# A change to a kernel

A Trainium2 kernel in raw Bass. Each change is traced through the code before it is run; then its result is given, and at the end why.

## The inputs

From the reference program:

~~~python
D_MODEL = 1024
BATCH = 1
SEQ = 256
DEPTH = 2
GDN_HEADS = D_MODEL // 256
GDN_DK = 128
GDN_DV = 128
GDN_CONV = 4
GDN_CHUNK = 64
MOBA_HEADS = D_MODEL // 128
MOBA_DH = 64
MOBA_BLOCK = 256
MOBA_TOPK = 3
MOBA_QCHUNK = 32
ROPE_DIMS = MOBA_DH // 4
ROPE_THETA = 500000.0
GDN_QK_W = GDN_HEADS * GDN_DK
GDN_V_W = GDN_HEADS * GDN_DV
MOBA_W = MOBA_HEADS * MOBA_DH
D_MIX = GDN_V_W + MOBA_W
IN_SPLITS = (GDN_QK_W, GDN_QK_W, GDN_V_W, GDN_HEADS, GDN_HEADS, GDN_V_W, MOBA_W, MOBA_W, MOBA_W)
N_IN = sum(IN_SPLITS)
D_FF = 256 * ((8 * D_MODEL // 3 + 255) // 256)
FFN_CONV = 3
DEEPNORM_ALPHA = (2 * DEPTH) ** 0.25
DEEPNORM_BETA = (8 * DEPTH) ** -0.25
LN_EPS = 1e-5
NORM_EPS = 1e-6
DEPTH_2 = 1
HEAD_DIM = 64
N_DIFF_HEADS = D_MODEL // 2 // (2 * HEAD_DIM)
DIFF_WIDTH = N_DIFF_HEADS * 2 * HEAD_DIM
N_DIL_HEADS = D_MODEL // 2 // HEAD_DIM
DIL_WIDTH = N_DIL_HEADS * HEAD_DIM
MIX_WIDTH = DIFF_WIDTH + DIL_WIDTH
DIL_PATTERNS = ((128, 1), (512, 4), (2048, 16))
def setup_inputs(seed=0):
    out = dict(first_inputs(seed))
    for name, value in second_inputs(seed + 1).items():
        if name != "x":
            out[name + "_2"] = value
    return out
def setup_inputs(seed=0):
    import zlib
    import numpy as np
    out = dict(_drawn_inputs(seed))
    spreads = {}
    factors = {'gdn_norm_g': 5.669,
     'ffn_conv_b': 5.227,
     'norm1_g_2': 2.776,
     'lam_q2_2': 5.885,
     'lam_k2_2': 4.862,
     'subln_g_2': 4.244,
     'norm2_g_2': 3.745,
     'norm_f_g_2': 2.871}
    for name, (base, spread) in spreads.items():
        noise = np.random.default_rng([zlib.crc32(name.encode()), seed]).standard_normal(out[name].shape)
        drawn = base * np.exp(spread * noise) if base else spread * noise
        out[name] = __import__('jax').numpy.asarray(drawn.astype(out[name].dtype))
    for name, factor in factors.items():
        out[name] = (out[name] * factor).astype(out[name].dtype)
    return out
~~~

## The kernel

This version passes the check below. Parts that the changes do not touch are left out, as marked.

~~~python
import numpy as np
from contextlib import ExitStack
import concourse.bass as bass
from concourse import mybir
F32 = mybir.dt.float32
U32 = mybir.dt.uint32
ACT = mybir.ActivationFunctionType
ALU = mybir.AluOpType
AX = mybir.AxisListType
P = 128
S = 256
T = S // P
D = 1024
KT = D // P
DEPTH = 2
H = 4
DK = 128
CHUNK = 64
FF = 2816
FT = FF // P
TAPS, FTAPS = 4, 3
ROPE_HALF, ROPE_THETA, DH = 8, 500000.0, 64
NE, CAP = 16, 32
BUCKETS, BIAS_HEADS = 32, 12
ALPHA = (2 * DEPTH) ** 0.25
LN_EPS, NORM_EPS, SUBLN_EPS = 1e-5, 1e-6, 1e-5
LAMBDA_INIT = 0.2
NEG = -1e30
RING = 4
SBUF_FLOATS = 53200
SLOT = 4096
OFF = {"q": 0, "k": 512, "v": 1024, "ab": 1536, "z": 1544, "qb": 2056, "kb": 2568, "vb": 3080}
UNITS_IN = ["q", "k", "v", "ab", "z", "qb", "kb", "vb"]
U_OUT, U_UP, U_DOWN = 8, 10, 21
DOWN_TILES = [4, 3, 3, 3, 3, 3, 3]
UNITS = 28
ROW_UNITS = 2 + len(DOWN_TILES)
UNITS_IN_2 = [0, 512, 1024, 1536, 2048, 2560]
GU_RING, D_RING = 4, 11
HALF = FF // 2
HT = HALF // P
PIECES = [(0, 512), (512, 512), (1024, 384)]
IN_BANKS = (0, 1, 4, 5, 0, 1, 6, 7, 4, 5)
UP_BANKS = (0, 1, 4, 5)
SECOND_BANKS = (0, 1, 4, 5, 0, 1, 4, 5, 4, 5, 4, 5)
SECOND_BANKS_AFTER = {4: 1, 5: 2, 6: 3, 7: 4, 8: 7, 9: 8, 10: 9, 11: 10}
AHEAD = 3
O_BANKS = (6, 1)
XE_BANKS, FIRST = (3, 4, 6, 7), 4 * CAP
ROWS_BANKS = (2, 3, 6, 7)
H2_BANKS = (0, 1, 4, 5)
HID_BANKS, OUT_BANKS = (3, 4, 6), (6, 7, 3, 4)
def constants():
# ... lines 54 to 82 left out
    parts["tok_col"] = np.concatenate([i, i + P], 1)
    own = (np.arange(NE)[:, None] == (np.arange(NE * CAP) // CAP)[None, :]) * 1.0
    parts["own"] = np.concatenate([own, np.zeros((P - NE, NE * CAP))])
    at, cols = {}, 0
    for name, a in parts.items():
# ... lines 88 to 90 left out
def bias_tables():
    rel = np.arange(-(S - 1), S + 1)
    n = np.abs(rel)
    half, exact = BUCKETS // 2, BUCKETS // 4
    nf = np.maximum(n, 1).astype(np.float32)
    large = exact + (np.log(nf / np.float32(exact)) / np.float32(np.log(1024 / exact)) * np.float32(half - exact)).astype(np.int32)
    bucket = np.where(rel > 0, half, 0) + np.where(n < exact, n, np.minimum(large, half - 1))
    count = (n <= 64) * 1 + (rel % 4 == 0) * 1 + (rel % 16 == 0) * 1
    table = np.zeros((BUCKETS + 1, 2 * S), np.float32)
    table[bucket, np.arange(2 * S)] = 1.0
    table[BUCKETS] = np.where(count > 0, np.log(np.maximum(count, 1)), NEG)
    takes = np.zeros((1, BIAS_HEADS), np.float32)
    takes[0, H:] = 1.0
    return table, takes
PER = dict(
    x_rows=4, rows_t0=2, x0_transposed=2, x0_copied=2, x1_transposed=4, x1_copied=4, conv_in=64, small_in=48,
    ln1_in=32, ln2_in=32, conv_transposed=1, conv_weights=1, projected=14, last_tap=6, convolved=6, channels_silu=6,
    projection_read=8, gate_logits=1, gate_inputs=1, gate_exps=1, decay_logs=1, squares=4, norm_sums=1,
# ... lines 109 to 116 left out
def build(nc, a, out, scratch, CAT):
    ctx = ExitStack()
    with ctx:
        free = SBUF_FLOATS
        arena = ctx.enter_context(nc.sbuf_tensor("arena", [P, free], F32))
        ps = [ctx.enter_context(nc.psum_tensor(f"bank{i}", [P, 512], F32)) for i in range(8)]
        sems = {}
        def sem(name):
            if name not in sems:
                sems[name] = ctx.enter_context(nc.semaphore(name))
            return sems[name]
        def at(l, name, k):
            return l * PER[name] + k
        class Region:
            def __init__(self, lo, hi):
                self.at, self.hi = lo, hi
            def take(self, *dims):
                n = int(np.prod(dims))
                assert self.at + n <= self.hi, (dims, self.at, n, self.hi)
                v = arena[:, self.at:self.at + n]
                self.at += n
                if len(dims) == 2:
                    v = v.rearrange("p (x y) -> p x y", y=dims[1])
                if len(dims) == 3:
                    v = v.rearrange("p (x y z) -> p x y z", y=dims[1], z=dims[2])
                if len(dims) == 4:
                    v = v.rearrange("p (x y z w) -> p x y z w", y=dims[1], z=dims[2], w=dims[3])
                return v
        NC = sum(n for _, n in CAT.values())
        keep = Region(0, free)
        const = keep.take(NC)
        table = lambda name: const[:, CAT[name][0]:CAT[name][0] + CAT[name][1]]
        ident, ones = table("ident"), table("ones")
        ln_eps, norm_eps, subln_eps = (table("eps")[:, i:i + 1] for i in range(3))
# ... lines 151 to 157 left out
        ring_at = keep.at
        ring = keep.take(RING, SLOT)
        after_ring = keep.at
        gate_up_ring = Region(ring_at, free).take(GU_RING, 2, FF)
        down_region = Region(ring_at + GU_RING * 2 * FF, free)
        down_ring = down_region.take(D_RING, D)
        after_experts_ring = down_region.at
        def slot(u, n=None):
            v = ring[:, u % RING, :]
            return v if n is None else v.rearrange("p (k n) -> p k n", n=n)
        layer_scratch = Region(after_ring, free)
        ln_g, ln_b = layer_scratch.take(D), layer_scratch.take(D)
# ... lines 170 to 178 left out
        def tiny(*dims):
            n = int(np.prod(dims))
            v = small[:, tiny_at[0]:tiny_at[0] + n]
            tiny_at[0] += n
            assert tiny_at[0] <= 240
            return v if len(dims) == 1 else v.rearrange("p (x y) -> p x y", y=dims[1])
# ... lines 185 to 222 left out
        probs_t_2 = second_attention.take(2, 4, S)
        bias12 = Region(after_experts_ring + T * D + D, free).take(BIAS_HEADS, 3 * P)
        diff_out = second_attention.take(T, 512)
        bias_scratch = Region(max(c_end, a_end), free)
        distance_bias, bucket_table, bucket_bias = bias_scratch.take(2 * S), bias_scratch.take(2 * S), bias_scratch.take(BIAS_HEADS)
        mix_flat = mixT.rearrange("p x y -> p (x y)")
        expert_gate = mix_flat[:, 0:HALF]
# ... lines 230 to 235 left out
        def second_tiny(*dims):
            n = int(np.prod(dims))
            v = c_tiny[:, second_tiny_at[0]:second_tiny_at[0] + n]
            second_tiny_at[0] += n
            assert second_tiny_at[0] <= 320
            return v if len(dims) == 1 else v.rearrange("p (x y) -> p x y", y=dims[1])
        router_w = second_tiny(KT, NE)
        topidx = second_tiny(CAP)[0:NE, :].bitcast(U32)
        sum_sq, inv_rms = second_tiny(T), second_tiny(T)
        neg_lambda = second_tiny(1)
        subln_gain = Region(second_attention.at, after_experts_ring).take(P)
        lambda_vectors = Region(second_attention.at + P, after_experts_ring).take(4, DH)
        lambda_parts = Region(second_attention.at + P + 256, after_experts_ring).take(8)
        router, rmax, rsum = second_tiny(T, NE), second_tiny(T), second_tiny(T)
        affT = one_hot.rearrange("p x y -> p (x y)")[0:NE, 0:S]
        affW = one_hot.rearrange("p x y -> p (x y)")[0:NE, S:2 * S]
        topv = chosen_x_t.rearrange("p x y -> p (x y)")[0:NE, 0:CAP]
        topf = chosen_x_t.rearrange("p x y -> p (x y)")[0:NE, 64:64 + CAP]
        spread = chosen_x_t.rearrange("p x y -> p (x y)")[0:NE, 512:1024]
        rep = chosen_x_t.rearrange("p x y -> p (x y)")[0:NE, 1024:1280]
        places, affinity = second_tiny(NE), second_tiny(NE)
        block = ctx.enter_context(nc.Block())
        @block.sync
        def _(sp):
            sp.dma_start(bucket_table[0:BUCKETS + 1, :], a["bias_table"]).then_inc(sem("bias_in"), 16)
            sp.dma_start(bucket_bias[0:BUCKETS, :], a["rel_bias_2"]).then_inc(sem("bias_in"), 16)
            sp.dma_start(bucket_bias[BUCKETS:BUCKETS + 1, :], a["takes"]).then_inc(sem("bias_in"), 16)
            sp.dma_start(x, a["x"][0].rearrange("(t p) n -> p t n", p=P)).then_inc(sem("x_in"), 16)
            sp.dma_start(const[:, 0:2 * P + 4], a["consts"][:, 0:2 * P + 4]).then_inc(sem("ident_in"), 16)
            sp.sem_inc(sem("rows_used"), ROW_UNITS)
            def used(l, u):
                if u in (0, 1, 2):
                    return "projected", at(l, "projected", 2 * (u + 1))
                if u == 3:
                    return "gate_logits", at(l, "gate_logits", 1)
                if u < U_OUT:
                    return "projected", at(l, "projected", 2 * u)
                if U_UP <= u < U_DOWN:
                    return "up_product", at(l, "up_product", 2 * (u - U_UP + 1))
                return "rows_used", (l + 1) * ROW_UNITS + (u - U_OUT + 1 if u < U_UP else u - U_DOWN + 3)
            def stream(l, u, halves, before=None):
                name, value = before or (used(l, u - RING) if u >= RING else used(l - 1, UNITS + u - RING))
                sp.wait_ge(sem(name), value)
                for to_, from_ in halves:
                    sp.dma_start(to_, from_).then_inc(sem(f"slot_in{u % RING}"), 16)
            def columns(w, l, c, n, u):
                v = w[bass.ds(l, 1), :, c:c + n].rearrange("o (k p) n -> p (o k) n", p=P)
                s = slot(u, 512)[:, :, 0:n]
                return [(s[:, 0:4], v[:, 0:4]), (s[:, 4:8], v[:, 4:8])]
            def rows(w, l, k0, n, u):
                v = w[bass.ds(l, 1), k0 * P:(k0 + n) * P, :].rearrange("o (k p) n -> p (o k) n", p=P)
                s = slot(u, 1024)
                h = n // 2
                return [(s[:, 0:h], v[:, 0:h]), (s[:, h:n], v[:, h:n])]
            def bcast(w, l, n):
                return w[bass.ds(l, 1), :].broadcast_to([P, n])
            with sp.Fori(0, DEPTH) as l:
                for u, name in enumerate(UNITS_IN):
                    stream(l, u, columns(a["w_in"], l, OFF[name], 8 if name == "ab" else 512, u))
                    if u == RING - 1:
                        sp.wait_ge(sem("x_rows"), at(l, "x_rows", 2))
                        c = a["gdn_conv_w"][bass.ds(l, 1)].rearrange("o j (t p) -> (o j t) p", p=P)
                        sp.dma_start(conv_rows[0:48, 0, :], c).then_inc(sem("conv_in"), 16)
                        f = a["ffn_conv_w"][bass.ds(l, 1)].rearrange("o j (t p) -> (o j t) p", p=P)
                        sp.dma_start(conv_rows[0:88, 1, :], f[0:88, :]).then_inc(sem("conv_in"), 16)
                        sp.dma_start(conv_rows[0:44, 2, :], f[88:132, :]).then_inc(sem("conv_in"), 8 * 2)
                        sp.dma_start(conv_rows[44:88, 2, :], a["ffn_conv_b"][bass.ds(l, 1)].rearrange("o (t p) -> (o t) p", p=P)).then_inc(sem("conv_in"), 16)
                        sp.dma_start(dt_bias, bcast(a["gdn_dt_bias"], l, H)).then_inc(sem("small_in"), 16)
                        sp.dma_start(a_log, bcast(a["gdn_a_log"], l, H)).then_inc(sem("small_in"), 16)
                        sp.dma_start(norm_gain, bcast(a["gdn_norm_g"], l, P)).then_inc(sem("small_in"), 16)
                        sp.dma_start(ln_g, bcast(a["ln1_g"], l, D)).then_inc(sem("ln1_in"), 16)
                        sp.dma_start(ln_b, bcast(a["ln1_b"], l, D)).then_inc(sem("ln1_in"), 16)
                for i in range(2):
                    stream(l, U_OUT + i, rows(a["w_out"], l, 4 * i, 4, U_OUT + i))
                for i in range(11):
                    u = U_UP + i
                    s = slot(u, 512)
                    g_ = a["w_up"][bass.ds(l, 1), :, 256 * i:256 * i + 256].rearrange("o (k p) n -> p (o k) n", p=P)
                    v_ = a["w_up"][bass.ds(l, 1), :, FF + 256 * i:FF + 256 * i + 256].rearrange("o (k p) n -> p (o k) n", p=P)
                    stream(l, u, [(s[:, :, 0:256], g_), (s[:, :, 256:512], v_)])
                    if i == RING - 1:
                        sp.wait_ge(sem("x_rows"), at(l, "x_rows", 4))
                        sp.dma_start(ln_g, bcast(a["ln2_g"], l, D)).then_inc(sem("ln2_in"), 16)
                        sp.dma_start(ln_b, bcast(a["ln2_b"], l, D)).then_inc(sem("ln2_in"), 16)
# ... lines 320 to 323 left out
            for u, c in enumerate(UNITS_IN_2):
                stream(DEPTH, u, columns(a["w_in_2"], 0, c, 512, u), ("projected_2", 2 * (u - RING + 1)) if u >= RING else None)
            for i in range(2):
                stream(DEPTH, 6 + i, rows(a["w_out_2"], 0, 4 * (1 - i), 4, 6 + i), ("projected_2", 2 * (3 + i)))
            sp.sem_inc(sem("gate_up_free"), GU_RING)
            sp.sem_inc(sem("down_free"), D_RING)
            def gate_up(e, k):
                for n, w in enumerate(("w_gate_2", "w_up_2")):
                    sp.dma_start(gate_up_ring[:, k % GU_RING, n, :], a[w][0, bass.ds(e, 1), k * P:(k + 1) * P, :].rearrange("o p n -> (o p) n")
                                 ).then_inc(sem(f"gu_in{k % GU_RING}"), 16)
            def down(e, k):
                sp.dma_start(down_ring[:, k % D_RING, :], a["w_down_2"][0, bass.ds(e, 1), k * P:(k + 1) * P, :].rearrange("o p n -> (o p) n")
                             ).then_inc(sem(f"d_in{k % D_RING}"), 16)
            sp.wait_ge(sem("projected_2"), 12)
# ... lines 338 to 340 left out
            for k in range(D_RING):
                down(0, k)
            sp.wait_ge(sem("rows_used"), (DEPTH + 1) * ROW_UNITS + 2)
            gate_up(0, 1)
            gate_up(0, 2)
            def stream_gate_up(e, ks):
                for k in ks:
                    sp.wait_ge(sem("gate_up_free"), e * KT + k + 1)
                    gate_up(e, k)
            def stream_down(e, ks):
                for k in ks:
                    sp.wait_ge(sem("down_free"), e * FT + k + 1)
                    down(e, k)
            stream_gate_up(0, range(GU_RING, KT))
            stream_gate_up(1, range(0, 2))
            stream_down(0, range(D_RING, FT))
            stream_gate_up(1, range(2, KT))
            stream_down(1, range(FT))
            with sp.Fori(2, NE) as e:
                stream_gate_up(e, range(KT))
                stream_down(e, range(FT))
            for t in range(T):
                sp.wait_ge(sem("final_rows"), t + 1)
                sp.dma_start(out[0, t * P:(t + 1) * P, :], x[:, t, :]).then_inc(sem("stored"), 16)
            sp.wait_ge(sem("stored"), 16 * T)
        @block.gpsimd
        def _(pool):
            pool.wait_ge(sem("slot_in1"), 32)
            pool.dma_start(const[:, 2 * P + 4:NC], a["consts"][:, 2 * P + 4:NC]).then_inc(sem("const_in"), 16)
            pool.wait_ge(sem("bias_copied"), 1)
            pool.wait_ge(sem("key_products"), 1)
            pool.dma_start(scratch.rearrange("h (p n) -> h p n", p=P), distance_bias[0:BIAS_HEADS, :].unsqueeze(1).broadcast_to([BIAS_HEADS, P, 2 * S])).then_inc(sem("bias_out"), 16)
            with pool.Fori(0, DEPTH) as l:
                pool.wait_ge(sem("projection_read"), at(l, "projection_read", 2))
                pool.wait_ge(sem("small_in"), l * 48 + 48)
                for t in range(T):
                    zz = z_gate[:, t, :].rearrange("p (h n) -> p h n", n=P)
                    last = nc.gpsimd.tensor_tensor(zz, zz, norm_gain.unsqueeze(1).broadcast_to([P, H, P]), ALU.mult)
                last.then_inc(sem("z_gated"), 1)
                pool.wait_ge(sem("key_products"), at(l, "key_products", 3))
                pool.wait_ge(sem("query_decays"), at(l, "query_decays", 1))
                for t in range(T):
                    qq = qkv[:, 0:4, t * P:(t + 1) * P]
                    last = nc.gpsimd.tensor_tensor(qq, qq, query_decay[:, 4 * t:4 * t + 4, :], ALU.mult)
                last.then_inc(sem("queries_decayed"), 1)
                pool.wait_ge(sem("q_swapped_read"), at(l, "q_swapped_read", 1))
                qo = qkv[:, 4:8, :]
                nc.gpsimd.tensor_tensor(qo, qo, table("sin").unsqueeze(1).broadcast_to([P, 4, S]), ALU.mult)
                nc.gpsimd.tensor_tensor(att_q, att_q, table("cos").unsqueeze(1).broadcast_to([P, 4, S]), ALU.mult)
                pool.drain()
                nc.gpsimd.tensor_tensor(att_q, att_q, qo, ALU.add).then_inc(sem("q_rotated"), 1)
            pool.wait_ge(sem("rows_used"), DEPTH * ROW_UNITS + 2)
            pool.dma_start(gain, a["norm1_g_2"].broadcast_to([P, D])).then_inc(sem("gain_in1"), 16)
            pool.wait_ge(sem("bias_out"), 16)
            for h in range(BIAS_HEADS):
                v = scratch[h:h + 1, P - 1:P - 1 + P * (2 * S - 1)].rearrange("o (p n) -> (o p) n", p=P)[:, 0:3 * P]
                pool.dma_start(bias12[:, h, :], v).then_inc(sem("bias_back"), 16)
            pool.dma_start(subln_gain, a["subln_g_2"].broadcast_to([P, P])).then_inc(sem("second_small_in"), 16)
            for n, name in enumerate(("lam_q1_2", "lam_k1_2", "lam_q2_2", "lam_k2_2")):
                pool.dma_start(lambda_vectors[:, n, :], a[name].broadcast_to([P, DH])).then_inc(sem("second_small_in"), 16)
            pool.dma_start(router_w, a["w_router_2"][0].rearrange("(k p) e -> p k e", p=P)).then_inc(sem("second_small_in"), 16)
            pool.wait_ge(sem("h1_rows"), T)
            pool.dma_start(gain, a["norm2_g_2"].broadcast_to([P, D])).then_inc(sem("gain_in2"), 16)
            pool.wait_ge(sem("h2_rows"), T)
            pool.dma_start(gain, a["norm_f_g_2"].broadcast_to([P, D])).then_inc(sem("gain_in3"), 16)
        LAYER_PAIRS = [("causal", n) for n in range(4)]
        SECOND_PAIRS = [("diff", n) for n in range(4)] + [("dil", n) for n in range(4)]
        SC, TR, PV = ((2, 3), (4, 5)), (6, 7), (0, 1)
        def attention_operands(kind):
            if kind == "causal":
                return att_q, att_k, att_v, att_scores, att_probs_t
            return (qaT, kaT, va, scores_2, probs_t_2) if kind == "diff" else (qdT, kdT, vd, scores_2, probs_t_2)
        def keys(kind, t):
            return P if kind == "causal" and t == 0 else S
        def score_banks(kind, i):
            return SC[0] if kind == "diff" else SC[i % 2]
        def out_read(l, pairs, pi):
            kind = pairs[pi][0]
            done = sum(1 for k_, _ in pairs[:pi + 1] if k_ == kind)
            return (sem("diff_read"), done) if kind == "diff" else (sem("attended_read"), at(l, "attended_read", done))
        @block.tensor
        def _(pe):
            mm, tr = nc.tensor.matmul, nc.tensor.transpose
            def unit_in(l, u):
                pe.wait_ge(sem(f"slot_in{u % RING}"), l * (UNITS // RING * 32) + 32 * (u // RING + 1))
            def transpose_x(src, t, done):
                for kh in range(2):
                    for k in range(4):
                        last = tr(ps[4 + 2 * t + kh][:, k * P:(k + 1) * P], src[:, t, (4 * kh + k) * P:(4 * kh + k + 1) * P], ident)
                    if t or kh:
                        last.then_inc(sem(done), 1)
            def second_tile(l, n):
                pe.wait_ge(sem("x_rows"), at(l, "x_rows", 2 * n + 2))
                transpose_x(x, 1, "x1_transposed")
                pe.wait_ge(sem("x1_copied"), at(l, "x1_copied", 2 * n + 2))
            def channels(u, j0, bank, t=None, step=1, half=None):
                w = slot(u, 512)
                lo, n = (0, S) if t is None else (t * P, P)
                for j in range(2) if half is None else (half,):
                    c = (j0 + j * step) * P
                    for k in range(KT):
                        last = mm(ps[bank][:, j * S + lo:j * S + lo + n], w[:, k, c:c + P], xT[:, k, lo:lo + n], start=(k == 0), stop=(k == KT - 1))
                return last
            def tokens(u, t, bank, half=None):
                w = slot(u, 512)
                for k in range(KT) if half is None else range(KT // 2 * half, KT // 2 * (half + 1)):
                    last = mm(ps[bank][:, :], xT[:, k, t * P:(t + 1) * P], w[:, k, :], start=(k == 0), stop=(k == KT - 1))
                return last
            def rows_product(l, lhsT, u0, tiles, ready, between=None, k_first=0):
                split = len(tiles) - 2
                done, K = 0, sum(tiles)
                def products(u, k0, t):
                    w = slot(u0 + u, 1024)
                    for kk in range(tiles[u]):
                        if t == 0:
                            ready(k0 + kk)
                        for nh in range(2):
                            last = mm(ps[ROWS_BANKS[2 * t + nh]][:, :], lhsT[:, (k0 + kk + k_first) % K, t * P:(t + 1) * P], w[:, kk, nh * 512:(nh + 1) * 512],
                                      start=(k0 + kk == 0), stop=(k0 + kk == K - 1))
                    return last
# ... lines 461 to 478 left out
            def attention(l, pairs, at_step={}):
                n = 2 * len(pairs)
                switch = 2 * sum(1 for kind, _ in pairs if kind == "diff")
                for i in range(n + 4):
# ... lines 483 to 495 left out
                    if 2 <= i < n + 2:
                        b = i - 2
                        kind, pr = pairs[b // 2]
                        E = attention_operands(kind)[3]
# ... lines 500 to 506 left out
                    if i >= 5 and i % 2 == 1:
# ... lines 508 to 510 left out
                        pe.wait_ge(sem("probs_copied"), at(l, "probs_copied", 2 * pi + 2))
                        if pi >= 2:
                            pe.wait_ge(*out_read(l, pairs, pi - 2))
                        bank = ps[PV[pi % 2]]
                        if kind == "diff":
                            for t in range(T):
                                for kt in range(T):
                                    last = mm(bank[:, t * P:(t + 1) * P], PT[:, pi % 2, kt, t * P:(t + 1) * P],
                                              v[:, kt, pr * P:(pr + 1) * P], start=(kt == 0), stop=(kt == T - 1))
                        else:
                            for m in range(2):
                                for kt in range(T):
                                    q0 = kt * P if kind == "causal" else 0
                                    last = mm(bank[64 * m:64 * m + 64, q0:S], v[:, kt, (2 * pr + m) * DH:(2 * pr + m + 1) * DH],
                                              PT[:, pi % 2, 2 * m + kt, q0:S], start=(kt == 0), stop=(kt == T - 1))
                        last.then_inc(sem("attended"), 1)
            pe.wait_ge(sem("ident_in"), 16)
            def first_tile(rows):
                pe.wait_ge(sem("x_rows"), rows)
                transpose_x(x, 0, "x0_transposed")
            pe.wait_ge(sem("bias_in"), 48)
            mm(ps[3][0:BIAS_HEADS, :], bucket_bias[0:BUCKETS + 1, :], bucket_table[0:BUCKETS + 1, :], start=True, stop=True).then_inc(sem("bias_product"), 1)
            first_tile(1)
            with pe.Fori(0, DEPTH) as l:
                pe.wait_ge(sem("x0_copied"), at(l, "x0_copied", 1))
                for i in range(AHEAD):
                    if i % 2 == 0:
                        unit_in(l, i // 2)
                    channels(i // 2, 2 * (i % 2), IN_BANKS[i], t=0)
                second_tile(l, 0)
                for i in range(6):
                    if i < AHEAD:
                        channels(i // 2, 2 * (i % 2), IN_BANKS[i], t=1).then_inc(sem("projected"), 1)
                    else:
                        if i % 2 == 0:
                            unit_in(l, i // 2)
                        if i >= 4:
                            pe.wait_ge(sem("convolved"), at(l, "convolved", i - 3))
                        channels(i // 2, 2 * (i % 2), IN_BANKS[i]).then_inc(sem("projected"), 1)
                    if i == 1:
                        pe.wait_ge(sem("conv_in"), at(l, "conv_in", 64))
                        tr(ps[2][:, 48:136], conv_rows[0:88, 1, :], ident[0:88, 0:88])
                        tr(ps[2][:, 136:224], conv_rows[0:88, 2, :], ident[0:88, 0:88])
                        tr(ps[2][:, 0:48], conv_rows[0:48, 0, :], ident[0:48, 0:48]).then_inc(sem("conv_transposed"), 1)
                unit_in(l, 3)
                unit_in(l, 4)
                pe.wait_ge(sem("conv_weights"), at(l, "conv_weights", 1))
                for t in range(T):
                    for k in range(KT):
                        tokens_of = xT[:, k, t * P:(t + 1) * P]
                        logits = mm(ps[2][:, 8 * t:8 * t + 8], tokens_of, slot(3, 512)[:, k, 0:8], start=(k == 0), stop=(k == KT - 1))
                        if (t, k) == (T - 1, KT - 1):
                            logits.then_inc(sem("gate_logits"), 1)
                        last = mm(ps[IN_BANKS[6 + t]][:, :], tokens_of, slot(4, 512)[:, k, :], start=(k == 0), stop=(k == KT - 1))
                    last.then_inc(sem("projected"), 1)
                pe.wait_ge(sem("squares"), at(l, "squares", 4))
                unit_in(l, 5)
                pe.wait_ge(sem("convolved"), at(l, "convolved", 3))
                for j in range(2):
                    for k in range(KT):
                        last = mm(ps[IN_BANKS[8]][:, j * S:(j + 1) * S], slot(5, 512)[:, k, j * P:(j + 1) * P], xT[:, k, :], start=(k == 0), stop=(k == KT - 1))
                        if j == 0:
                            for n in (2 * k, 2 * k + 1):
# ... lines 574 to 650 left out
                def fill(i, half):
                    if half == 0:
                        if i == 0:
                            pe.wait_ge(sem("w_copied"), at(l, "w_copied", 1))
                        if i == 2:
                            pe.wait_ge(sem("new_values"), at(l, "new_values", 1))
                        if i % 2 == 0:
                            unit_in(l, 6 + i // 2)
                    last = channels(6, 2 * i, 4 + i, half=half) if i < 2 else tokens(7, i - 2, i, half=half)
                    if half:
                        last.then_inc(sem("projected"), 1)
# ... lines 662 to 691 left out
                def outputs_transposed(t):
                    pe.wait_ge(sem("output_rows"), at(l, "output_rows", t + 1))
                    for h in range(H):
                        last = tr(ps[O_BANKS[t]][:, h * P:(h + 1) * P], u_rows[:, 4 * t + h, :], ident)
                    last.then_inc(sem("output_transposed"), 1)
                def second_outputs():
                    outputs_transposed(1)
                    pe.wait_ge(sem("output_mixed"), at(l, "output_mixed", 1))
                outputs_transposed(0)
                attention(l, LAYER_PAIRS, {2: second_outputs, 7: lambda: pe.wait_ge(sem("output_mixed"), at(l, "output_mixed", 2))})
                rows_product(l, mixT, U_OUT, [4, 4], lambda k: k >= 4 and pe.wait_ge(sem("attended_read"), at(l, "attended_read", k - 3)),
                             lambda: first_tile(at(l, "x_rows", 3)))
                def up(j, t=None):
                    return channels(U_UP + j // 2, j % 2, UP_BANKS[j % 4], t=t, step=2)
# ... lines 706 to 719 left out
                rows_product(l, hidT, U_DOWN, DOWN_TILES, lambda k: pe.wait_ge(sem("hidden_ready"), at(l, "hidden_ready", k + 1)),
                             lambda: first_tile(at(l, "x_rows", 5)))
            L = DEPTH
            pe.wait_ge(sem("h1_rows"), 1)
# ... lines 724 to 732 left out
            def project(n):
                u, i = n // 2, n % 2
                if n < AHEAD:
                    last = channels(u, 2 * i, SECOND_BANKS[n], t=1)
                else:
                    if i == 0:
                        unit_in(L, u)
                    if n in SECOND_BANKS_AFTER:
                        pe.wait_ge(sem("projected_2_read"), SECOND_BANKS_AFTER[n])
                    last = tokens(u, i, SECOND_BANKS[n]) if u in (2, 5) else channels(u, 2 * i, SECOND_BANKS[n])
                last.then_inc(sem("projected_2"), 1)
# ... lines 744 to 748 left out
            def dilated_then_differential(k):
                if k < 4:
                    pe.wait_ge(sem("attended_read"), at(L, "attended_read", k + 1))
                if k == 4:
                    pe.wait_ge(sem("diff_rows"), 4)
                    for t in range(T):
                        for h in range(H):
                            last = tr(ps[t][:, h * P:(h + 1) * P], diff_out[:, t, h * P:(h + 1) * P], ident)
                    last.then_inc(sem("diff_transposed"), 1)
                    pe.wait_ge(sem("diff_mixed"), 2)
# ... lines 759 to 783 left out
            def other_experts_tokens():
                pe.wait_ge(sem("chosen_tokens_copied"), 2)
                for k in range(KT):
                    if k >= 4:
                        pe.wait_ge(sem("chosen_tokens_copied"), 2 + k - 3)
                    for t in range(T):
                        last = mm(ps[XE_BANKS[k % 4]][:, 0:NE * CAP - FIRST], normed_rows[:, t, k * P:(k + 1) * P], one_hot[:, t, FIRST:NE * CAP], start=(t == 0), stop=(t == T - 1))
                    last.then_inc(sem("chosen_tokens"), 1)
# ... lines 792 to 826 left out
        def _(act):
            f = nc.scalar.activation
            def copy_x1T(l, n):
                act.wait_ge(sem("x1_transposed"), at(l, "x1_transposed", 2 * n + 2))
                f(xT[:, 4:8, P:2 * P], ps[7][:, :].rearrange("p (x y) -> p x y", y=P), ACT.Copy).then_inc(sem("x1_copied"), 1)
            def attention(l, pairs, at_step={}):
                n = 2 * len(pairs)
                for i in range(n + 5):
                    if i < n:
                        E = attention_operands(pairs[i // 2][0])[3]
# ... lines 837 to 840 left out
                        last.then_inc(sem("exps"), 1)
                    if i in at_step:
                        at_step[i]()
                    if 2 <= i < n + 2:
                        b = i - 2
                        kind, pr = pairs[b // 2]
                        PT = attention_operands(kind)[4]
                        act.wait_ge(sem("probs_transposed"), at(l, "probs_transposed", b + 1))
                        if b // 2 >= 2:
                            act.wait_ge(sem("attended"), at(l, "attended", b // 2 - 1))
                        w = 2 if kind == "diff" else 4
                        kts = T * P // keys(kind, b % 2)
                        f(PT[:, b // 2 % 2, 0:w:kts, (b % 2) * P:(b % 2 + 1) * P],
                          ps[TR[b % 2]][:, 0:w * P].rearrange("p (x y) -> p x y", y=P)[:, ::kts, :], ACT.Copy).then_inc(sem("probs_copied"), 1)
                    if i >= 6 and i % 2 == 0:
                        pi = (i - 6) // 2
                        kind, pr = pairs[pi]
                        if kind != "diff":
                            act.wait_ge(sem("attended"), at(l, "attended", pi + 1))
                            f(mixT[:, 4 + pr, :], ps[PV[pi % 2]][:, 0:S], ACT.Copy).then_inc(sem("attended_read"), 1)
            with act.Fori(0, DEPTH) as l:
                copy_x1T(l, 0)
                act.wait_ge(sem("conv_weights"), at(l, "conv_weights", 1))
                for i in range(7):
                    if i < 6:
                        act.wait_ge(sem("projected"), at(l, "projected", i + 1))
                        for j in range(2):
                            c = 2 * i + j
                            last = f(qkv[:, c, :], ps[IN_BANKS[i]][:, j * S:(j + 1) * S], ACT.Copy, scale=conv_w[:, 36 + c:37 + c])
                        last.then_inc(sem("last_tap"), 1)
                    if i:
                        act.wait_ge(sem("convolved"), at(l, "convolved", i))
                        v = qkv[:, 2 * i - 2:2 * i, :]
                        f(v, v, ACT.Silu).then_inc(sem("channels_silu"), 1)
                for i in range(4):
                    act.wait_ge(sem("channels_silu"), at(l, "channels_silu", i + 1))
                    f(qk_squares[:, i, :], qkv[:, 2 * i:2 * i + 2, :].rearrange("p x y -> p (x y)"), ACT.Square).then_inc(sem("squares"), 1)
                for i in (6, 7):
                    act.wait_ge(sem("projected"), at(l, "projected", i + 1))
                    f(z_gate[:, i % 2, :], ps[IN_BANKS[i]][:, :], ACT.Silu).then_inc(sem("projection_read"), 1)
                act.wait_ge(sem("gate_inputs"), at(l, "gate_inputs", 1))
# ... lines 882 to 889 left out
                def copy_qb(i):
                    act.wait_ge(sem("projected"), at(l, "projected", i + 1))
                    f(att_q[:, 2 * (i % 2):2 * (i % 2) + 2, :].rearrange("p x y -> p (x y)"), ps[IN_BANKS[i]][:, :], ACT.Copy).then_inc(sem("projection_read"), 1)
# ... lines 893 to 941 left out
                def outputs_copied(t):
                    act.wait_ge(sem("output_transposed"), at(l, "output_transposed", t + 1))
                    f(mixT[:, 0:4, t * P:(t + 1) * P], ps[O_BANKS[t]][:, :].rearrange("p (x y) -> p x y", y=P), ACT.Copy).then_inc(sem("output_mixed"), 1)
                outputs_copied(0)
                attention(l, LAYER_PAIRS, {2: lambda: outputs_copied(1)})
                def layer_norm_root(n, t):
                    act.wait_ge(sem("norm_stats"), at(l, "norm_stats", 2 * n + t + 1))
                    f(inv_std[:, t, :], mean_var[:, t, 1:2], ACT.Sqrt, bias=ln_eps).then_inc(sem("norm_root"), 1)
# ... lines 950 to 967 left out
            L = DEPTH
            def rms(n, t):
                if n == 0:
                    act.wait_ge(sem("x_rows"), at(L, "x_rows", t + 1))
                elif n == 1:
                    act.wait_ge(sem("second_rows"), t + 1)
                else:
                    act.wait_ge(sem("expert_added"), NE * T - T + t + 1)
                squares = (xT if (n, t) == (1, 0) else mixT).rearrange("p x y -> p (x y)")[:, 0:D]
                f(squares, x[:, t, :], ACT.Square, accum_out=sum_sq[:, t:t + 1])
                act.drain()
                f(inv_rms[:, t:t + 1], sum_sq[:, t:t + 1], ACT.Sqrt, scale=1.0 / D, bias=norm_eps).then_inc(sem("rms_root"), 1)
# ... lines 980 to 982 left out
            def copy_projected(n):
                u, i = n // 2, n % 2
                dst = (qaT, kaT, va, qdT, kdT, vd)[u]
                act.wait_ge(sem("projected_2"), n + 1)
                d_ = dst[:, i, :] if u in (2, 5) else dst[:, 2 * i:2 * i + 2, :].rearrange("p x y -> p (x y)")
                f(d_, ps[SECOND_BANKS[n]][:, :], ACT.Copy).then_inc(sem("projected_2_read"), 1)
# ... lines 989 to 1028 left out
        def _(v):
            w = nc.vector
            def attention(l, pairs, at_step={}):
                n = 2 * len(pairs)
                for i in range(n + 5):
# ... lines 1034 to 1050 left out
                    if 1 <= i <= n:
                        b = i - 1
                        kind, pr = pairs[b // 2]
                        E = attention_operands(kind)[3]
                        v.wait_ge(sem("exps"), at(l, "exps", b + 1))
                        w.reciprocal(inv_sum[:, b % 4, :], exp_sum[:, b % 4, :])
                        v.drain()
                        if kind == "diff":
                            w.tensor_scalar(inv_sum[:, b % 4, 1:2], inv_sum[:, b % 4, 1:2], neg_lambda, None, ALU.mult)
                            v.drain()
                            w.tensor_scalar(E[:, b % 4, 1, :], E[:, b % 4, 1, :], inv_sum[:, b % 4, 1:2], None, ALU.mult)
                            v.drain()
                            w.scalar_tensor_tensor(E[:, b % 4, 0, :], E[:, b % 4, 0, :], inv_sum[:, b % 4, 0:1], E[:, b % 4, 1, :], ALU.mult, ALU.add).then_inc(sem("probs"), 1)
                        else:
                            n_ = keys(kind, b % 2)
                            for m in range(2):
                                last = w.tensor_scalar(E[:, b % 4, m, 0:n_], E[:, b % 4, m, 0:n_], inv_sum[:, b % 4, m:m + 1], None, ALU.mult)
                            last.then_inc(sem("probs"), 1)
                    if i >= 6 and i % 2 == 0:
                        pi = (i - 6) // 2
                        kind, pr = pairs[pi]
                        if kind == "diff":
                            v.wait_ge(sem("attended"), at(l, "attended", pi + 1))
                            w.tensor_copy(diff_out[:, :, pr * P:(pr + 1) * P], ps[PV[pi % 2]][:, 0:S].rearrange("p (t n) -> p t n", n=P)).then_inc(sem("diff_read"), 1)
            v.wait_ge(sem("bias_product"), 1)
            w.tensor_copy(distance_bias[0:BIAS_HEADS, :], ps[3][0:BIAS_HEADS, :]).then_inc(sem("bias_copied"), 1)
            v.wait_ge(sem("x_in"), 16)
            v.nop().then_inc(sem("x_rows"), 2)
            def copy_x0T(value):
                v.wait_ge(sem("x0_transposed"), value)
                for kh in range(2):
                    last = w.tensor_copy(xT[:, 4 * kh:4 * kh + 4, 0:P], ps[4 + kh][:, :].rearrange("p (x y) -> p x y", y=P))
                last.then_inc(sem("x0_copied"), 1)
            def copy_x1T(l, n):
                v.wait_ge(sem("x1_transposed"), at(l, "x1_transposed", 2 * n + 1))
                w.tensor_copy(xT[:, 0:4, P:2 * P], ps[6][:, :].rearrange("p (x y) -> p x y", y=P)).then_inc(sem("x1_copied"), 1)
            def layer_norm(l, n):
                v.wait_ge(sem(("ln1_in", "ln2_in")[n]), l * 32 + 32)
                for t in range(T):
                    if t == 0:
                        v.wait_ge(sem("rows_t0"), at(l, "rows_t0", n + 1))
                    else:
                        v.wait_ge(sem("rows_used"), (l + 1) * ROW_UNITS + (ROW_UNITS if n else 2))
                    for nh in range(2):
                        xs = x[:, t, nh * 512:(nh + 1) * 512]
                        w.scalar_tensor_tensor(xs, xs, ALPHA, ps[ROWS_BANKS[2 * t + nh]][:, :], ALU.mult, ALU.add)
                    v.drain()
                    for nh in range(2):
                        w.bn_stats(stats[:, t, nh, :], x[:, t, nh * 512:(nh + 1) * 512])
                    v.drain()
                    w.bn_aggr(mean_var[:, t, :], stats[:, t, :, :]).then_inc(sem("norm_stats"), 1)
                    v.drain()
                    w.scalar_tensor_tensor(x[:, t, :], x[:, t, :], mean_var[:, t, 0:1], ln_g, ALU.subtract, ALU.mult)
                    v.wait_ge(sem("norm_root"), at(l, "norm_root", 2 * n + t + 1))
                    w.reciprocal(inv_std[:, t, :], inv_std[:, t, :])
                    v.drain()
                    w.scalar_tensor_tensor(x[:, t, :], x[:, t, :], inv_std[:, t, :], ln_b, ALU.mult, ALU.add).then_inc(sem("x_rows"), 1)
                    if t == 0:
                        copy_x0T(at(l, "x0_transposed", n + 2))
            copy_x0T(1)
            with v.Fori(0, DEPTH) as l:
                copy_x1T(l, 0)
                v.wait_ge(sem("conv_transposed"), at(l, "conv_transposed", 1))
                w.tensor_copy(conv_w, ps[2][:, 0:224]).then_inc(sem("conv_weights"), 1)
                v.drain()
                for i in range(6):
                    v.wait_ge(sem("last_tap"), at(l, "last_tap", i + 1))
                    for s in range(1, TAPS):
                        for j in range(2):
                            c = 2 * i + j
                            last = w.scalar_tensor_tensor(qkv[:, c, s:S], ps[IN_BANKS[i]][:, j * S:(j + 1) * S - s], conv_w[:, 12 * (3 - s) + c:12 * (3 - s) + c + 1],
                                                          qkv[:, c, s:S], ALU.mult, ALU.add)
                        if s < TAPS - 1:
                            v.drain()
                    last.then_inc(sem("convolved"), 1)
                v.wait_ge(sem("const_in"), 16)
                v.wait_ge(sem("gate_logits"), at(l, "gate_logits", 1))
                v.wait_ge(sem("small_in"), l * 48 + 48)
                ab = ps[2][:, 0:16].rearrange("p (t n) -> p t n", n=8)
                w.tensor_add(a_logit, ab[:, :, 0:H], dt_bias.unsqueeze(1).broadcast_to([P, T, H]))
                w.tensor_copy(b_logit, ab[:, :, H:2 * H])
# ... lines 1132 to 1176 left out
                def level(lv, t):
                    w.tensor_mul(level_part[:, 4 * t:4 * t + 4, :], A_all[:, 4 * t:4 * t + 4, :], table(f"level{lv}").unsqueeze(1).broadcast_to([P, H, P])).then_inc(sem("level_masked"), 1)
# ... lines 1179 to 1186 left out
                def tile(y, t):
                    return y[:, 4 * t:4 * t + 4, :]
                def in_heads(bank):
                    return ps[bank][:, :].rearrange("p (h n) -> p h n", n=P)
# ... lines 1191 to 1218 left out
                for c in range(S // CHUNK):
                    t, lo = c // 2, CHUNK * (c % 2)
                    rows_ = slice(lo, lo + CHUNK)
                    if c == 0:
                        v.nop().then_inc(sem("new_values"), 1)
                    else:
                        v.wait_ge(sem("predicted"), at(l, "predicted", c))
# ... lines 1226 to 1238 left out
                def outputs(t):
                    v.wait_ge(sem("output_root"), at(l, "output_root", t + 1))
                    w.reciprocal(out_root[:, 4 * t:4 * t + 4], out_root[:, 4 * t:4 * t + 4])
                    v.drain()
                    for h in range(H):
                        last = w.scalar_tensor_tensor(u_rows[:, 4 * t + h, :], ps[7 * (1 - t)][:, h * P:(h + 1) * P], out_root[:, 4 * t + h:4 * t + h + 1],
                                                      z_gate[:, t, h * P:(h + 1) * P], ALU.mult, ALU.mult)
                    last.then_inc(sem("output_rows"), 1)
# ... lines 1247 to 1276 left out
            def rms(n, t, dst, done):
                if t == 0:
                    v.wait_ge(sem(f"gain_in{n + 1}"), 16)
                v.wait_ge(sem("rms_root"), 2 * n + t + 1)
                w.reciprocal(inv_rms[:, t:t + 1], inv_rms[:, t:t + 1])
                v.drain()
                w.scalar_tensor_tensor(dst[:, t, :], x[:, t, :], inv_rms[:, t:t + 1], gain, ALU.mult, ALU.mult).then_inc(sem(done), 1)
            L = DEPTH
# ... lines 1285 to 1300 left out
            v.drain()
            v.wait_ge(sem("bias_back"), 16 * BIAS_HEADS)
            attention(L, SECOND_PAIRS)
            diff_squares = scores_2.rearrange("p x y z -> p (x y z)")[:, 0:1024]
# ... lines 1305 to 1318 left out
            for t in range(T):
                if t == 0:
                    v.wait_ge(sem("rows_t0"), at(L, "rows_t0", 1))
                else:
                    v.wait_ge(sem("rows_used"), (DEPTH + 1) * ROW_UNITS + 2)
                for nh in range(2):
                    xs = x[:, t, nh * 512:(nh + 1) * 512]
# ... lines 1326 to 1351 left out
            v.drain()
            w.tensor_mul(spread.rearrange("p (e s) -> p e s", s=CAP), topf.unsqueeze(1).broadcast_to([NE, NE, CAP]), table("own")[0:NE, :].rearrange("p (e s) -> p e s", s=CAP))
            w.tensor_copy(rep[:, 0:P].rearrange("p (q s) -> p q s", s=CAP), topf.unsqueeze(1).broadcast_to([NE, 4, CAP]))
            w.tensor_copy(rep[:, P:2 * P].rearrange("p (q s) -> p q s", s=CAP), topv.unsqueeze(1).broadcast_to([NE, 4, CAP]))
# ... lines 1356 to 1363 left out
            def expert(e, first=False):
                v.wait_ge(sem("chosen_tokens_copied"), 2 if first else 2 + KT)
                w.tensor_copy(expert_x, chosen_x_t[:, :, bass.ds(e * CAP, CAP)])
                w.tensor_scalar(placing, table("tok_row"), places[:, bass.ds(e, 1)], affinity[:, bass.ds(e, 1)], ALU.is_equal, ALU.mult)
                v.drain().then_inc(sem("expert_tokens"), 1)
                if first:
# ... lines 1370 to 1395 left out
_INS = ["x", "w_in", "gdn_conv_w", "gdn_a_log", "gdn_dt_bias", "gdn_norm_g", "w_out", "ln1_g", "ln1_b", "w_up",
        "ffn_conv_w", "ffn_conv_b", "w_down", "ln2_g", "ln2_b", "norm1_g_2", "w_in_2", "lam_q1_2", "lam_k1_2",
        "lam_q2_2", "lam_k2_2", "subln_g_2", "w_out_2", "rel_bias_2", "norm2_g_2", "w_router_2", "w_gate_2",
        "w_up_2", "w_down_2", "norm_f_g_2"]
def kernel(**inputs):
    import concourse.bacc as bacc
    from concourse.bass_utils import run_bass_kernel_spmd
    nc = bacc.Bacc("TRN2", target_bir_lowering=False, num_devices=1)
    consts, cat = constants()
    table, takes = bias_tables()
    arrays = {"consts": consts, "bias_table": table, "takes": takes}
    for name in _INS:
        v = np.ascontiguousarray(inputs[name])
        arrays[name] = v.reshape(1, -1) if v.ndim == 1 else v
    a = {name: nc.dram_tensor("in_" + name, v.shape, mybir.dt.from_np(v.dtype), kind="ExternalInput").ap() for name, v in arrays.items()}
    out = nc.dram_tensor("out", (1, S, D), F32, kind="ExternalOutput").ap()
    scratch = nc.dram_tensor("bias_rows", (BIAS_HEADS, P * 2 * S), F32, kind="Internal").ap()
# ... lines 1413 to 1416 left out
~~~

## The check

Each version is built for the chip and then run in the instruction-level simulator with its race detector on. The run must end, and the outputs must be finite and agree with the reference within bounds. A version can fail by a data race, a semaphore race, a deadlock, NaN or inf, wrong values, a read of memory that it has not written, or a refusal by the build. The simulator fills memory that was never written with NaN and refuses most reads of bytes that still belong to an earlier tile. The race detector takes semaphore waits and drains, with what follows from them, as order. Queue order serves between TensorE's matmuls and transposes, except in the row-tile case below; on another engine it does not order a compute instruction's write after an earlier compute instruction's read, whatever the distance. It also counts as data races, when nothing orders them, two engines on one PSUM bank and 32-partition quadrant, reads included; two matmuls from different row tiles of one tiling mode into one bank and quadrant; and two Pool instructions in which different Q7 cores both read or both write the same 16 partitions, the cores being counted from each operand's start partition. A wait on an engine's compute instruction covers its earlier compute instructions. Most reads of SBUF or PSUM bytes last written under another tensor's name are refused, padding included.

## Change 1, to the kernel above

~~~diff
--- before.py
+++ after.py
@@ -257,11 +257,7 @@
         block = ctx.enter_context(nc.Block())
         @block.sync
         def _(sp):
-            sp.dma_start(bucket_table[0:BUCKETS + 1, :], a["bias_table"]).then_inc(sem("bias_in"), 16)
-            sp.dma_start(bucket_bias[0:BUCKETS, :], a["rel_bias_2"]).then_inc(sem("bias_in"), 16)
-            sp.dma_start(bucket_bias[BUCKETS:BUCKETS + 1, :], a["takes"]).then_inc(sem("bias_in"), 16)
-            sp.dma_start(x, a["x"][0].rearrange("(t p) n -> p t n", p=P)).then_inc(sem("x_in"), 16)
-            sp.dma_start(const[:, 0:2 * P + 4], a["consts"][:, 0:2 * P + 4]).then_inc(sem("ident_in"), 16)
+            sp.dma_start(x[:, 0, :], a["x"][0, 0:P, :]).then_inc(sem("x_in0"), 16)
             sp.sem_inc(sem("rows_used"), ROW_UNITS)
             def used(l, u):
                 if u in (0, 1, 2):
@@ -290,7 +286,14 @@
             def bcast(w, l, n):
                 return w[bass.ds(l, 1), :].broadcast_to([P, n])
             with sp.Fori(0, DEPTH) as l:
+                name, value = used(l - 1, UNITS - RING)
+                sp.wait_ge(sem(name), value)
+                for j in range(2):
+                    w_ = a["w_in"][bass.ds(l, 1), :, 256 * j:256 * j + 256].rearrange("o (k p) n -> p (o k) n", p=P)
+                    sp.dma_start(slot(0, 512)[:, :, 256 * j:256 * j + 256], w_).then_inc(sem("first_columns" if j == 0 else "slot_in0"), 16)
                 for u, name in enumerate(UNITS_IN):
+                    if u == 0:
+                        continue
                     stream(l, u, columns(a["w_in"], l, OFF[name], 8 if name == "ab" else 512, u))
                     if u == RING - 1:
                         sp.wait_ge(sem("x_rows"), at(l, "x_rows", 2))
@@ -365,6 +368,10 @@
             sp.wait_ge(sem("stored"), 16 * T)
         @block.gpsimd
         def _(pool):
+            pool.dma_start(x[:, 1, :], a["x"][0, P:S, :]).then_inc(sem("x_in1"), 16)
+            pool.dma_start(bucket_table[0:BUCKETS + 1, :], a["bias_table"]).then_inc(sem("bias_in"), 16)
+            pool.dma_start(bucket_bias[0:BUCKETS, :], a["rel_bias_2"]).then_inc(sem("bias_in"), 16)
+            pool.dma_start(bucket_bias[BUCKETS:BUCKETS + 1, :], a["takes"]).then_inc(sem("bias_in"), 16)
             pool.wait_ge(sem("slot_in1"), 32)
             pool.dma_start(const[:, 2 * P + 4:NC], a["consts"][:, 2 * P + 4:NC]).then_inc(sem("const_in"), 16)
             pool.wait_ge(sem("bias_copied"), 1)
@@ -422,7 +429,8 @@
         def _(pe):
             mm, tr = nc.tensor.matmul, nc.tensor.transpose
             def unit_in(l, u):
-                pe.wait_ge(sem(f"slot_in{u % RING}"), l * (UNITS // RING * 32) + 32 * (u // RING + 1))
+                r = u % RING
+                pe.wait_ge(sem(f"slot_in{r}"), l * (UNITS // RING * 32 - 16 * (r == 0)) + 32 * (u // RING + 1) - 16 * (r == 0))
             def transpose_x(src, t, done):
                 for kh in range(2):
                     for k in range(4):
@@ -528,13 +536,15 @@
             def first_tile(rows):
                 pe.wait_ge(sem("x_rows"), rows)
                 transpose_x(x, 0, "x0_transposed")
+            first_tile(1)
             pe.wait_ge(sem("bias_in"), 48)
             mm(ps[3][0:BIAS_HEADS, :], bucket_bias[0:BUCKETS + 1, :], bucket_table[0:BUCKETS + 1, :], start=True, stop=True).then_inc(sem("bias_product"), 1)
-            first_tile(1)
             with pe.Fori(0, DEPTH) as l:
                 pe.wait_ge(sem("x0_copied"), at(l, "x0_copied", 1))
                 for i in range(AHEAD):
-                    if i % 2 == 0:
+                    if i == 0:
+                        pe.wait_ge(sem("first_columns"), l * 16 + 16)
+                    else:
                         unit_in(l, i // 2)
                     channels(i // 2, 2 * (i % 2), IN_BANKS[i], t=0)
                 second_tile(l, 0)
@@ -858,6 +868,7 @@
                         if kind != "diff":
                             act.wait_ge(sem("attended"), at(l, "attended", pi + 1))
                             f(mixT[:, 4 + pr, :], ps[PV[pi % 2]][:, 0:S], ACT.Copy).then_inc(sem("attended_read"), 1)
+            act.dma_start(const[:, 0:2 * P + 4], a["consts"][:, 0:2 * P + 4]).then_inc(sem("ident_in"), 16)
             with act.Fori(0, DEPTH) as l:
                 copy_x1T(l, 0)
                 act.wait_ge(sem("conv_weights"), at(l, "conv_weights", 1))
@@ -1072,10 +1083,8 @@
                         if kind == "diff":
                             v.wait_ge(sem("attended"), at(l, "attended", pi + 1))
                             w.tensor_copy(diff_out[:, :, pr * P:(pr + 1) * P], ps[PV[pi % 2]][:, 0:S].rearrange("p (t n) -> p t n", n=P)).then_inc(sem("diff_read"), 1)
-            v.wait_ge(sem("bias_product"), 1)
-            w.tensor_copy(distance_bias[0:BIAS_HEADS, :], ps[3][0:BIAS_HEADS, :]).then_inc(sem("bias_copied"), 1)
-            v.wait_ge(sem("x_in"), 16)
-            v.nop().then_inc(sem("x_rows"), 2)
+            v.wait_ge(sem("x_in0"), 16)
+            v.nop().then_inc(sem("x_rows"), 1)
             def copy_x0T(value):
                 v.wait_ge(sem("x0_transposed"), value)
                 for kh in range(2):
@@ -1108,6 +1117,10 @@
                     if t == 0:
                         copy_x0T(at(l, "x0_transposed", n + 2))
             copy_x0T(1)
+            v.wait_ge(sem("x_in1"), 16)
+            v.nop().then_inc(sem("x_rows"), 1)
+            v.wait_ge(sem("bias_product"), 1)
+            w.tensor_copy(distance_bias[0:BIAS_HEADS, :], ps[3][0:BIAS_HEADS, :]).then_inc(sem("bias_copied"), 1)
             with v.Fori(0, DEPTH) as l:
                 copy_x1T(l, 0)
                 v.wait_ge(sem("conv_transposed"), at(l, "conv_transposed", 1))
~~~

### Trace

1. The diff, hunk by hunk:
   - Sync preamble: the three bias loads, the whole-x load and the ident load go; `x[:, 0, :]` is loaded on `x_in0`.
   - Sync layer loop: unit 0 becomes two column loads into slot 0, signalling `first_columns` (columns 0-255) and `slot_in0` (columns 256-511).
   - Pool preamble: `x[:, 1, :]` on `x_in1`, plus the three bias loads.
   - `unit_in`: thresholds for r = 0 are lowered.
   - PE preamble: `first_tile(1)` comes before the bias product. Layer start: i = 0 waits on `first_columns`, the others on `unit_in`.
   - ACT: the `ident_in` load.
   - DVE: `x_rows` is raised 1 and later 1; the bias copy from bank 3 moves after `copy_x0T(1)`.

2. Is x read before its load? The DVE executes `wait_ge(sem("x_in0"), 16)` and the nop raises `x_rows` to 1. PE's `first_tile(1)` waits for 1 and transposes tile 0 only. `second_tile(0, 0)` waits for `x_rows` 2, which follows `x_in1` at 16. Sync's wait for `x_rows` 2 at u = 3 also still comes true. The two loads write disjoint halves of x, each on its own semaphore. Both are covered.

3. Is `ident` there for the transposes? `pe.wait_ge(sem("ident_in"), 16)` remains above `first_tile`, and the increment now comes from the ACT queue. The load is a plain DMA, legal from ACT. Its columns 0 to 2P+3 are disjoint from Pool's load from 2P+4. ACT's later use of eps follows PE and DVE results that themselves follow `ident_in`.

4. Can the preamble deadlock? PE needs `x_rows` 1, then `bias_in` 48, which Pool issues without any wait. DVE's `copy_x0T(1)` needs only `first_tile`, now ahead of the bias product on PE. DVE then waits for `x_in1` and `bias_product`; neither depends on DVE. Pool's `slot_in1` wait of 32 is met by unit 1, streamed before Sync's `x_rows` wait. No cycle appears.

5. Does bank 3 collide, or get overwritten before its copy? The bias product writes bank 3 while DVE reads banks 4 and 5. The DVE copy of bank 3 precedes `copy_x1T(0, 0)` on DVE. PE waits for `x1_copied` 2, which includes that DVE increment, before anything past `second_tile`; before that it uses banks 0, 1, 4, 6 and 7. The copy is therefore ordered ahead of later uses of bank 3 on PE.

6. Slot 0 reuse by Sync: `used(l - 1, UNITS - RING)` takes u = 24, giving `rows_used` at l*9 + 24 - 21 + 3 = l*9 + 6. Before the change, `stream` with u = 0 used `used(l - 1, 24)`, the same value; the preamble `sem_inc` of 9 meets it for l = 0. The reassigned `name` is rebound by the `for`. Each load is 128 x 8 x 256 floats, the form of the `w_up` loads.

7. Counts on slot 0 within the layers. There are 28/4 = 7 units per slot, so the other slots gain 224 a layer. Slot 0 gains 16 for unit 0 and 32 for each of six others: 208. `unit_in(l, 0)` waits for 208l + 16, `unit_in(l, 4)` for 208l + 48, and unit 24 for 208l + 32*7 - 16 = 208l + 208. For l = 0 these are 16, 48 and 208; for l = 1 they are 224, 256 and 416. All are exact. `first_columns` at 16(l + 1) has one increment per layer.

8. Do the matmuls match the split? i = 0 is `channels(0, 0, bank 0)`, which reads columns 0-255 after `first_columns`. i = 1 uses j0 = 2, columns 256-511, after `unit_in(l, 0)`. i = 2 waits `unit_in(l, 1)`. i = 3 in the later loop uses unit 1, already awaited. The layers are sound.

9. `unit_in` is also used past the loop, with `L = DEPTH`. How does slot 0 fill there? `stream(DEPTH, u, columns(a["w_in_2"], 0, c, 512, u), ...)` is unchanged: `columns` returns two halves, k 0-3 and k 4-7, and `stream` puts +16 on `slot_in0` for each. Starting from 416, unit 0 takes the semaphore to 448 and unit 4 to 480.

10. What does PE wait for? `project(8)` has u = 4, i = 0 and runs `unit_in(L, u)`: r = 0, so 2*208 + 32*2 - 16 = 464. Unit 4 complete is 480. The formula subtracts 16 in the second block too, although unit 0 there signals `slot_in0` twice. Any wait through `unit_in(L, 0)` would be at 432 against 448; the caller for n < AHEAD is in left-out lines, so the printed u = 4 case carries the finding.

11. Can a later line close it? Sync issues unit 4 after `projected_2` reaches 2 and puts both halves in flight without a wait between them. The value 464 is 448 plus one load's 16, so either half's increment, or a mixture of both, can meet it. The Trainium skill's DMA page says two DMAs in flight that share a semaphore can pass an early threshold through mixed engine completions, and that one queue gives no completion order. After the wait, `channels(4, 0, SECOND_BANKS[8])` reads all eight k tiles of slot 0. The intervening wait on `projected_2_read` concerns PSUM evacuation and says nothing about the load. Nothing covers the remaining half.

12. Weighing: the preamble, the layer counts and the split are sound. The second block's slot 0 waits are 16 short. The first consequence is a wait at the midpoint of two concurrent increments, a semaphore race that does not depend on the schedule; the unordered read of half a weight slot comes right after it, as a data race. Wrong values would follow only if the late half were actually late. The forecast is a semaphore race, with a data race the close alternative.

Verdict before the run: it fails with a semaphore race (chance of passing: 4 in 100).

### Result

The version failed with a semaphore race.

~~~text
SemaphoreRace: PE (I-2502) waits for semaphore $103 slot_in0 >= 432, which can be met by SP (I-479) (incremented it to 432) and also by SP (I-480) (incremented it to 448): on hardware the wait may pass after either.
~~~

## Trying a fix

Step 10 already found this fault. PE's wait for 432 is its `unit_in(L, 0)` value, against 448 when unit 0 is complete; SP I-479 and I-480 are that unit's two halves, from 416. The wait for unit 4, 464 against 480, has the same slip.

~~~diff
--- before.py
+++ after.py
@@ -431,5 +431,5 @@
             def unit_in(l, u):
                 r = u % RING
-                pe.wait_ge(sem(f"slot_in{r}"), l * (UNITS // RING * 32 - 16 * (r == 0)) + 32 * (u // RING + 1) - 16 * (r == 0))
+                pe.wait_ge(sem(f"slot_in{r}"), l * (UNITS // RING * 32 - 16 * (r == 0)) + 32 * (u // RING + 1) - 16 * (r == 0 and not isinstance(l, int)))
             def transpose_x(src, t, done):
                 for kh in range(2):
~~~

In the layers `l` is the loop's value, so the counts stay 208l + 16 and so on. With `L = DEPTH`, a plain integer, slot 0 waits become 448 and 480, each the full count of both halves. Other slots are unchanged. The risks are a loop value that counts as `int`, which would ask for 16 too many and hang, and a later fault that this one hid. Both look small. Chance of passing: 89 in 100.

The patched version passed the check.

The run confirms the counts: with `- 16 * (r == 0 and not isinstance(l, int))`, the check passes, and the patched version was not run on a chip. The patch cures the fault and gives up no part of the change; the waits it raises are the counts of two whole loads. It leans on `l` being an integer only after the loop. Another place is Sync: one half of unit 0 there could signal `first_columns`, with a matching wait on PE.

## Why change 1 failed

A wait for at least a count is safe from an increment that it did not count if that increment is ordered after the wait, or after the increments that were counted. The wait reported has neither order: unit 0's two halves after the loop are issued with no wait between them, so neither is ordered after the other or after PE's wait.

Before the change `unit_in` asked for both halves of a unit. The next loads into that slot were issued only behind a wait on a use of the slot that itself came after PE's wait, so no uncounted increment was left loose. The lines that raise `rows_used` and `up_product` on PE are left out, so for those units this rests on the first version's pass.

A chip is exposed too. The Trainium skill's DMA page says that completions of two in-flight DMAs sharing a semaphore can mix, so the early count does not show which bytes landed, and `channels` reads all eight k tiles. The failing version was not run on a chip, so wrong numbers there were not seen.

The trace in hindsight. The forecast was right, by the real cause. Steps 9 to 11 decided it.

Step 4 is false in "neither depends on DVE": `bias_product` follows `first_tile(1)` on PE, which waits for `x_rows` 1, raised by the DVE nop. That nop comes earlier on DVE, so there is still no cycle.

Step 10 rested on `project(8)` because the call for unit 0 is left out; its conditional value for that unit turned out to be the wait reported. The data race named in step 12 would have the same cause; no run reported it, and the patched version, which waits for both halves, passed.

To carry over. When a change alters how many increments some loads give a semaphore and a shared wait formula is changed to match, evaluate the formula at every caller against the increments issued there, including a block after the loop that reuses the slot. Where an increment is left uncounted, look for an order that puts it after the wait or after the increments counted.
